# Rescheduling of the late modulation loads and sums, the output-mix tail, and the rope and S5 set-up work across engines

A Trainium2 kernel in raw Bass, reviewed for correctness before it was run.

## The reference

~~~python
import math
import jax, jax.numpy as jnp
from jax import lax
import numpy as np
D_MODEL = 1024
BATCH = 1
SEQ = 512
DEPTH = 1
SSM_CH = 16
D_SSM = 512
SSM_GROUPS = D_SSM // SSM_CH
SSM_STATE = 64
N_HEADS = 8
HEAD_DIM = 64
D_ATTN = N_HEADS * HEAD_DIM
D_MIX = D_SSM + D_ATTN
IDX_HEADS = 8
IDX_DIM = 64
TOPK_MAX = 256
Q_BLOCK = 128
D_FF = 2816
CONV_W = 3
ROPE_THETA = 10000.0
EPS = 1e-6
D_IN_PROJ = D_SSM + 3 * D_ATTN + IDX_HEADS * IDX_DIM + IDX_DIM + IDX_HEADS
kernel_name = "hymba_s5_dsa_convffn_adaln"
def _rmsnorm(x, g):
    xf = x.astype(jnp.float32)
    return xf * lax.rsqrt(jnp.mean(xf * xf, axis=-1, keepdims=True) + EPS) * g.astype(jnp.float32)
def _modulate(xn, shift, scale):
    return xn * (1.0 + scale[:, None, :].astype(jnp.float32)) + shift[:, None, :].astype(jnp.float32)
def _rope(x, pos):
    d = x.shape[-1]
    inv = ROPE_THETA ** (-jnp.arange(0, d, 2, dtype=jnp.float32) / d)
    ang = pos.astype(jnp.float32)[..., None] * inv
    cos = jnp.cos(ang)[:, :, None, :]
    sin = jnp.sin(ang)[:, :, None, :]
    xf = x.astype(jnp.float32)
    x1, x2 = xf[..., : d // 2], xf[..., d // 2:]
    return jnp.concatenate([x1 * cos - x2 * sin, x1 * sin + x2 * cos], axis=-1)
def _s5_mixer(u, log_dt, a_re, a_im, b_re, b_im, c_re, c_im, d_skip, w_glu, b_glu):
    bsz, L, _ = u.shape
    uf = u.astype(jnp.float32).reshape(bsz, L, SSM_GROUPS, SSM_CH)
    dt = jnp.exp(log_dt.astype(jnp.float32))[:, None]
    lr = a_re.astype(jnp.float32)
    li = a_im.astype(jnp.float32)
    mag = jnp.exp(lr * dt)
    lb_re = mag * jnp.cos(li * dt)
    lb_im = mag * jnp.sin(li * dt)
    den = lr * lr + li * li
    nr, ni = lb_re - 1.0, lb_im
    coef_re = (nr * lr + ni * li) / den
    coef_im = (ni * lr - nr * li) / den
    br = b_re.astype(jnp.float32)
    bi = b_im.astype(jnp.float32)
    bb_re = coef_re[..., None] * br - coef_im[..., None] * bi
    bb_im = coef_re[..., None] * bi + coef_im[..., None] * br
    bu_re = jnp.einsum('blgc,gpc->blgp', uf, bb_re)
    bu_im = jnp.einsum('blgc,gpc->blgp', uf, bb_im)
    a_re_t = jnp.broadcast_to(lb_re, bu_re.shape)
    a_im_t = jnp.broadcast_to(lb_im, bu_im.shape)
    def combine(e1, e2):
        a1r, a1i, b1r, b1i = e1
        a2r, a2i, b2r, b2i = e2
        return (a2r * a1r - a2i * a1i,
                a2r * a1i + a2i * a1r,
                a2r * b1r - a2i * b1i + b2r,
                a2r * b1i + a2i * b1r + b2i)
    _, _, xr, xi = lax.associative_scan(combine, (a_re_t, a_im_t, bu_re, bu_im), axis=1)
    y = (jnp.einsum('blgp,gcp->blgc', xr, c_re.astype(jnp.float32))
         - jnp.einsum('blgp,gcp->blgc', xi, c_im.astype(jnp.float32))
         + d_skip.astype(jnp.float32).reshape(SSM_GROUPS, SSM_CH) * uf)
    y = jax.nn.gelu(y.reshape(bsz, L, D_SSM))
    return y * jax.nn.sigmoid(y @ w_glu.astype(jnp.float32) + b_glu.astype(jnp.float32))
def _dsa_mixer(q, k, v, qi, ki, wi):
    bsz, L = q.shape[0], q.shape[1]
    topk = min(TOPK_MAX, L // 4)
    nblk = L // Q_BLOCK
    scale = 1.0 / math.sqrt(HEAD_DIM)
    key_pos = jnp.arange(L, dtype=jnp.int32)
    def to_blocks(t):
        t = t.reshape((bsz, nblk, Q_BLOCK) + t.shape[2:])
        return jnp.moveaxis(t, 1, 0)
    def one_block(args):
        qb, qib, wib, start = args
        qpos = start + jnp.arange(Q_BLOCK, dtype=jnp.int32)
        s_h = jnp.einsum('bthd,bsd->bths', qib, ki)
        s_idx = jnp.einsum('bths,bth->bts', jax.nn.relu(s_h), wib)
        causal = key_pos[None, :] <= qpos[:, None]
        s_idx = jnp.where(causal[None], s_idx, -jnp.inf)
        _, sel = lax.top_k(s_idx, topk)
        valid = sel <= qpos[None, :, None]
        kg = jax.vmap(lambda kk, ii: kk[ii])(k, sel)
        vg = jax.vmap(lambda vv, ii: vv[ii])(v, sel)
        logits = jnp.einsum('bthd,btkhd->bhtk', qb, kg) * scale
        logits = jnp.where(valid[:, None], logits, -jnp.inf)
        p = jax.nn.softmax(logits, axis=-1)
        return jnp.einsum('bhtk,btkhd->bthd', p, vg.astype(jnp.float32))
    starts = jnp.arange(nblk, dtype=jnp.int32) * Q_BLOCK
    out = lax.map(one_block, (to_blocks(q), to_blocks(qi), to_blocks(wi), starts))
    out = jnp.moveaxis(out, 0, 1)
    return out.reshape(bsz, L, D_ATTN)
def _causal_dwconv(h, w, b):
    L = h.shape[1]
    hp = jnp.pad(h, ((0, 0), (CONV_W - 1, 0), (0, 0)))
    out = b.astype(jnp.float32)
    for j in range(CONV_W):
        out = out + w[j].astype(jnp.float32) * hp[:, j:j + L, :]
    return out
def setup_inputs(seed: int = 0) -> dict:
    key = jax.random.key(seed)
    ks = jax.random.split(key, 32)
    f32 = jnp.float32
    nrm = lambda k, shape, s: (jax.random.normal(k, shape, f32) * s)
    Dp = DEPTH
    x = jax.random.normal(ks[0], (BATCH, SEQ, D_MODEL), f32)
    c = jax.random.normal(ks[1], (BATCH, D_MODEL), f32)
    positions = jnp.broadcast_to(jnp.arange(SEQ, dtype=jnp.int32), (BATCH, SEQ))
    w_ada = nrm(ks[2], (Dp, D_MODEL, 6 * D_MODEL), 0.5 * D_MODEL ** -0.5)
    b_ada = nrm(ks[3], (Dp, 6 * D_MODEL), 0.02)
    norm_mix = 1.0 + nrm(ks[4], (Dp, D_MODEL), 0.02)
    w_in = nrm(ks[5], (Dp, D_MODEL, D_IN_PROJ), D_MODEL ** -0.5)
    ssm_log_dt = jax.random.uniform(ks[6], (Dp, SSM_GROUPS), f32, math.log(1e-3), math.log(1e-1))
    ssm_a_re = -0.5 + nrm(ks[7], (Dp, SSM_GROUPS, SSM_STATE), 0.01)
    ssm_a_im = (math.pi * jnp.arange(SSM_STATE, dtype=f32))[None, None, :] + nrm(ks[8], (Dp, SSM_GROUPS, SSM_STATE), 0.01)
    ssm_b_re = nrm(ks[9], (Dp, SSM_GROUPS, SSM_STATE, SSM_CH), (2 * SSM_CH) ** -0.5)
    ssm_b_im = nrm(ks[10], (Dp, SSM_GROUPS, SSM_STATE, SSM_CH), (2 * SSM_CH) ** -0.5)
    ssm_c_re = nrm(ks[11], (Dp, SSM_GROUPS, SSM_CH, SSM_STATE), (2 * SSM_STATE) ** -0.5)
    ssm_c_im = nrm(ks[12], (Dp, SSM_GROUPS, SSM_CH, SSM_STATE), (2 * SSM_STATE) ** -0.5)
    ssm_d = nrm(ks[13], (Dp, D_SSM), 1.0)
    ssm_w_glu = nrm(ks[14], (Dp, D_SSM, D_SSM), D_SSM ** -0.5)
    ssm_b_glu = nrm(ks[15], (Dp, D_SSM), 0.01)
    q_norm = 1.0 + nrm(ks[16], (Dp, HEAD_DIM), 0.02)
    k_norm = 1.0 + nrm(ks[17], (Dp, HEAD_DIM), 0.02)
    out_norm_ssm = 1.0 + nrm(ks[18], (Dp, D_SSM), 0.02)
    out_norm_attn = 1.0 + nrm(ks[19], (Dp, D_ATTN), 0.02)
    w_out = nrm(ks[20], (Dp, D_MIX, D_MODEL), D_MIX ** -0.5)
    norm_ffn = 1.0 + nrm(ks[21], (Dp, D_MODEL), 0.02)
    w_up = nrm(ks[22], (Dp, D_MODEL, 2 * D_FF), D_MODEL ** -0.5)
    conv_w = nrm(ks[23], (Dp, CONV_W, 2 * D_FF), CONV_W ** -0.5)
    conv_b = nrm(ks[24], (Dp, 2 * D_FF), 0.01)
    w_down = nrm(ks[25], (Dp, D_FF, D_MODEL), D_FF ** -0.5)
    return {"x": x, "c": c, "positions": positions, "w_ada": w_ada, "b_ada": b_ada,
            "norm_mix": norm_mix, "w_in": w_in, "ssm_log_dt": ssm_log_dt,
            "ssm_a_re": ssm_a_re, "ssm_a_im": ssm_a_im, "ssm_b_re": ssm_b_re,
            "ssm_b_im": ssm_b_im, "ssm_c_re": ssm_c_re, "ssm_c_im": ssm_c_im,
            "ssm_d": ssm_d, "ssm_w_glu": ssm_w_glu, "ssm_b_glu": ssm_b_glu,
            "q_norm": q_norm, "k_norm": k_norm, "out_norm_ssm": out_norm_ssm,
            "out_norm_attn": out_norm_attn, "w_out": w_out, "norm_ffn": norm_ffn,
            "w_up": w_up, "conv_w": conv_w, "conv_b": conv_b, "w_down": w_down}
def reference(x, c, positions, w_ada, b_ada, norm_mix, w_in, ssm_log_dt, ssm_a_re, ssm_a_im,
              ssm_b_re, ssm_b_im, ssm_c_re, ssm_c_im, ssm_d, ssm_w_glu, ssm_b_glu,
              q_norm, k_norm, out_norm_ssm, out_norm_attn, w_out, norm_ffn, w_up,
              conv_w, conv_b, w_down):
    bsz, L, _ = x.shape
    h = x.astype(jnp.float32)
    cs = jax.nn.silu(c.astype(jnp.float32))
    for l in range(DEPTH):
        mod = cs @ w_ada[l].astype(jnp.float32) + b_ada[l].astype(jnp.float32)
        sh1, sc1, g1, sh2, sc2, g2 = jnp.split(mod, 6, axis=-1)
        hn = _modulate(_rmsnorm(h, norm_mix[l]), sh1, sc1)
        proj = hn @ w_in[l].astype(jnp.float32)
        o = 0
        u = proj[..., o:o + D_SSM]; o += D_SSM
        q = proj[..., o:o + D_ATTN].reshape(bsz, L, N_HEADS, HEAD_DIM); o += D_ATTN
        k = proj[..., o:o + D_ATTN].reshape(bsz, L, N_HEADS, HEAD_DIM); o += D_ATTN
        v = proj[..., o:o + D_ATTN].reshape(bsz, L, N_HEADS, HEAD_DIM); o += D_ATTN
        qi = proj[..., o:o + IDX_HEADS * IDX_DIM].reshape(bsz, L, IDX_HEADS, IDX_DIM); o += IDX_HEADS * IDX_DIM
        ki = proj[..., o:o + IDX_DIM]; o += IDX_DIM
        wi = proj[..., o:o + IDX_HEADS] * (IDX_HEADS ** -0.5 * IDX_DIM ** -0.5)
        y_ssm = _s5_mixer(u, ssm_log_dt[l], ssm_a_re[l], ssm_a_im[l], ssm_b_re[l], ssm_b_im[l],
                          ssm_c_re[l], ssm_c_im[l], ssm_d[l], ssm_w_glu[l], ssm_b_glu[l])
        qr = _rope(_rmsnorm(q, q_norm[l]), positions)
        kr = _rope(_rmsnorm(k, k_norm[l]), positions)
        qir = _rope(qi, positions)
        kir = _rope(ki[:, :, None, :], positions)[:, :, 0, :]
        y_attn = _dsa_mixer(qr, kr, v, qir, kir, wi)
        y_mix = jnp.concatenate([_rmsnorm(y_ssm, out_norm_ssm[l]),
                                 _rmsnorm(y_attn, out_norm_attn[l])], axis=-1)
        h = h + g1[:, None, :] * (y_mix @ w_out[l].astype(jnp.float32))
        hn2 = _modulate(_rmsnorm(h, norm_ffn[l]), sh2, sc2)
        up = _causal_dwconv(hn2 @ w_up[l].astype(jnp.float32), conv_w[l], conv_b[l])
        gate, val = up[..., :D_FF], up[..., D_FF:]
        h = h + g2[:, None, :] * ((jax.nn.gelu(gate) * val) @ w_down[l].astype(jnp.float32))
    return h.astype(x.dtype)
_drawn_inputs = setup_inputs
def setup_inputs(seed=0):
    import zlib
    import numpy as np
    out = dict(_drawn_inputs(seed))
    spreads = {}
    factors = {'norm_mix': 4.404,
     'ssm_log_dt': 34.856,
     'ssm_a_re': 64.0,
     'ssm_a_im': 28.48,
     'ssm_b_re': 45.456,
     'ssm_b_im': 41.576,
     'ssm_c_re': 43.912,
     'ssm_c_im': 40.712,
     'ssm_b_glu': 26.691,
     'q_norm': 8.0,
     'k_norm': 8.0,
     'out_norm_ssm': 25.488,
     'out_norm_attn': 25.868,
     'norm_ffn': 8.0,
     'conv_b': 32.126}
    for name, (base, spread) in spreads.items():
        noise = np.random.default_rng([zlib.crc32(name.encode()), seed]).standard_normal(out[name].shape)
        drawn = base * np.exp(spread * noise) if base else spread * noise
        out[name] = __import__('jax').numpy.asarray(drawn.astype(out[name].dtype))
    for name, factor in factors.items():
        out[name] = (out[name] * factor).astype(out[name].dtype)
    return out
~~~

## The kernel before

This version passed the check below.

Parts that the change does not touch are left out, as marked.

~~~python
import math
from contextlib import ExitStack
import numpy as np
import concourse.bass as bass
from concourse import mybir
F32 = mybir.dt.float32
F32R = mybir.dt.float32r
I32 = mybir.dt.int32
ALU = mybir.AluOpType
ACT = mybir.ActivationFunctionType
AX = mybir.AxisListType.X
P = 128
SEQ, D_MODEL = 512, 1024
TT, KD = SEQ // P, D_MODEL // P
HEADS, HD = 8, 64
HALF = HD // 2
CH, GROUPS, STATE = 16, 32, 64
GP = GROUPS // 2
GH = GP // 2
NG = 2 * GH
CHUNK = 8
NCH = SEQ // CHUNK
TOPK = min(256, SEQ // 4)
D_FF, CONV_W = 2816, 3
FT = D_FF // P
UPS = FT // 2
EPS = 1e-6
ARENA = 30120
UNIT = 2048
TAIL = HD + HEADS
ATT_SCALE = 1.0 / math.sqrt(HD)
WI_SCALE = HEADS ** -0.5 * HD ** -0.5
MAGIC = 12582912.0
RSQRT_GUESS = 1597463007.0
TAKEN = -3.4028234663852886e38
FUTURE = -3.0e38
MASK = -1.0e30
# ... lines 38 to 44 left out
TWO_PI = parts(2 * math.pi, 8, 4)
LN2 = parts(math.log(2.0), 12, 2)
U_QI, U_K, U_Q, U_U, U_V, U_GLU, U_OUT = 0, 2, 4, 6, 8, 10, 11
U_UP = U_OUT + 4
U_DOWN = U_UP + 2 * UPS
UNITS = U_DOWN + FT // 2
ADA_DVE = (8, 6)
X_BANKS = (6, 7, 4)
COLS = {U_U: 0, U_Q: 512, U_K: 1024, U_V: 1536, U_QI: 2048}
ATT_UNITS = TT * HEADS
S5_AT = {0: ("values", 2, 0), 1: ("values", 3, 0), 2: ("V", 0, 0), 3: ("V", 0, 1), 4: ("V", 1, 0), 5: ("V", 1, 1),
         6: ("u", 0, 0), 7: ("lags", 0, 0), 10: ("lags", 1, 0), 11: ("states", 0, 0), 12: ("u", 1, 0), 13: ("states", 1, 0),
         14: ("y", 0, 0), 15: ("y", 1, 0), 18: ("g", 0, 0), 20: ("g", 1, 0),
         21: ("glu", 0, 0), 22: ("glu", 1, 0), 23: ("glu", 2, 0), 24: ("glu", 3, 0)}
LAST_Y = 15
S5_LAST_G = 21
GELU_AT = {17: 0, 20: 1}
ADA_STEPS = {n: 2 for n in range(24, 32)}
GATE2_AT = {1: (0, 1, 2), 2: (0,), 3: (0, 1, 2), 4: (0,)}
GATE2_SUM = 8
SQUARE_AT = {20: (0,), 22: (1,), 24: (4,), 25: (5,), 26: (6,), 27: (7,), 28: (2,)}
ROUNDS = {**{i: 2 for i in range(8)}, **{i: 4 for i in range(8, 12)}, 16: 3, 17: 3, 18: 2, 19: 1, 20: 2, 21: 2, 22: 2, 23: 1}
def top_k_rounds(i):
    t = i // HEADS + 1
    return ((t,),) * ROUNDS.get(i, 0), ((t,) if i < 24 and i % HEADS == 7 else ())
KEEP_BUSY = (*range(8, 24, 2), 28, 30)
OUT_BANK = ((4, 6, 7, 5), (0, 1, 2, 3))
LOGITS = 3
LO_DVE = U_GLU
def layer(nc, x, c, positions, w_ada, b_ada, norm_mix, w_in, ssm_log_dt, ssm_a_re, ssm_a_im, ssm_b_re,
          ssm_b_im, ssm_c_re, ssm_c_im, ssm_d, ssm_w_glu, ssm_b_glu, q_norm, k_norm, out_norm_ssm,
          out_norm_attn, w_out, norm_ffn, w_up, conv_w, conv_b, w_down, inv_freq, out):
    u_dram = nc.dram_tensor("u_dram", (SEQ, 512), F32, kind="Internal").ap()
    y_dram = nc.dram_tensor("y_dram", (SEQ, 512), F32, kind="Internal").ap()
    lag_dram = nc.dram_tensor("lag_dram", (CH, GROUPS, 2 * CHUNK - 1, CH), F32, kind="Internal").ap()
    with ExitStack() as ctx:
        def sb(name, shape, dt=F32, stack=ctx):
            return stack.enter_context(nc.sbuf_tensor(name, shape, dt))
        def sem(name):
            return ctx.enter_context(nc.semaphore(name))
        bank = [ctx.enter_context(nc.psum_tensor(f"bank{i}", [P, 512], F32)) for i in range(8)]
# ... lines 86 to 116 left out
        KEYS = [P * (t + 1) for t in range(TT)]
        KEYS_AT = [sum(KEYS[:t]) for t in range(TT)]
        q_t, k_t = cut(0, 4, SEQ), cut(2048, 4, SEQ)
        v_tok = cut(4096, TT, 512)
        y_attn, y_ssm = cut(6144, TT, 512), cut(8192, TT, 512)
        pre, rot, rot_q = cut(12800, TT, 512), cut(14848, TT, 512), cut(10240, TT, 512)
        tmp = cut(16896, 512)
        ki_rot = cut(17408, 512)
        score = [cut(19880 + KEYS_AT[t], KEYS[t]) for t in range(TT)]
        bias = [cut(21160, P)] + score[1:]
        rope = cut(22440, 6, TT, HD)
        vec_rows = cut(18432, 4, P)
        tail_t = cut(17408, 512)[0:TAIL]
        ki_w = cut(19616, TT, TAIL)
        d_eye = cut(25000, GP, CH)[0:2 * CH]
        b_glu_row = cut(25512, 512)[0:1]
        square_at = [up32[:].rearrange("p a n -> p (a n)"), cut(18944, D_MODEL)]
        ada_first = cut(0, 2, KD, 2, 512)
        ada_first_acc = cut(16384, 2, 2, 512)
        halves = [[cut(a, 2, D_MODEL) for a in (26024, 28072)],
                  [s5_mem[:, a:a + 2048].rearrange("p (k n) -> p k n", k=2) for a in (2048, 6144)],
                  [cut(a, 2, D_MODEL) for a in (0, 2048)], [cut(a, 2, D_MODEL) for a in (4096, 14336)]]
        ada_late = [halves[i] for i in (0, 1, 0, 1, 2, 3)]
        gate2_w = [cut(3072, 4, D_MODEL), cut(7168, 4, D_MODEL)]
        gate1_row, gate2_row = cut(13056, D_MODEL), cut(26024, D_MODEL)
        ada_late_acc = [cut(a, D_MODEL) for a in (12032, 21288, 22440, 25000)]
        logit = cut(10240, LOGITS, 512)
        prob, prob_t = cut(14336, 2, 512), cut(15360, 2, 512)
        lag_w = [cut(16384, 2, GH, CHUNK + 1, CH), cut(12032, 2, GH, CHUNK + 1, CH)]
        turn = cut(8192, 2, GP, NCH)
        s5_b, s5_c = cut(21288, 2, GP, CH), cut(21800, 2, GP, CH)
        power = cut(19072, 2, CHUNK + 1, GP)
        power_neg = cut(22312, CHUNK, GP)
        power_back = cut(19360, 2, CHUNK, GP)
        s5_bb = cut(22440, 2, GP, CH)
# ... lines 152 to 155 left out
        turn_part = [cut(17408, 512), cut(17920, 512)]
        s5_p = cut(18688, 24, GP)
        scan_r = cut(23464, GH, NCH)
        s5_v = [s5_mem[:, a:a + 2048].rearrange("p (g r n) -> p g r n", g=GH, r=2) for a in (0, 2048)]
# ... lines 160 to 211 left out
        S = {n: sem(n) for n in (
# ... lines 213 to 256 left out
        def _(sp):
# ... lines 258 to 273 left out
            w_in_k = w_in[0].rearrange("(k p) n -> p k n", p=P)
            def later_ada(n, parts=(0, 1)):
                a, k0 = 2048 + D_MODEL * (n // 2), 4 * (n % 2)
                for h in parts:
                    load(ada_late[n][h], wa[:, k0 + 2 * h:k0 + 2 * h + 2, a:a + D_MODEL], f"ada_next_loaded{n % 2}")
            for n0 in (U_QI, U_K, U_Q, U_U, U_V):
                for kh in range(2):
                    if n0 == U_QI:
# ... lines 282 to 284 left out
                if n0 == U_QI:
                    sp.wait_ge(S["ada_acc_ready"], 1)
                    load(tail_raw, w_in_k[:, :, 2560:2560 + TAIL], "tail_raw")
                    for i, bsrc in enumerate((ssm_b_re, ssm_b_im)):
                        load(s5_b[:, i], bsrc[0].rearrange("(g q) p h -> (q p) g h", q=2), "s5_loaded")
                if n0 == U_K:
                    sp.wait_ge(S["x_t_ready"], KD)
                    for i, csrc in enumerate((ssm_c_re, ssm_c_im)):
# ... lines 293 to 303 left out
            def out_unit(n):
                unit(U_OUT + n, unit_view(w_raw, U_OUT + n, 4, 512),
                     w_out_k[:, 4 * (n % 2):4 * (n % 2) + 4, 512 * (n // 2):512 * (n // 2) + 512])
            out_unit(0)
# ... lines 308 to 322 left out
            sp.wait_ge(S["s5_state"], 2)
            sp.wait_ge(S["y_mm"], 2)
            later_ada(0, (0,))
            y_load(0)
            sp.wait_ge(S["y_mm"], 4)
            later_ada(0, (1,))
            y_load(1)
            later_ada(1)
            load(gate1_row, b_ada[0, 2048:3072].partition_broadcast(P), "gate1_row")
            out_unit(1)
            sp.wait_ge(S["ada_used"], 1)
            later_ada(2)
            sp.wait_ge(S["ada_used"], 2)
            later_ada(3)
            for t in range(TT):
                load(xh[:, t, :], x[0, t * P:(t + 1) * P, :], "x_again")
            out_unit(2)
            sp.wait_ge(S["y_attn_ready"], TT)
            later_ada(4)
            later_ada(5)
            out_unit(3)
            w_up_k = w_up[0].rearrange("(k p) (s n) -> p k s n", p=P, s=2)
            def up_units(j):
                for kh in range(2):
                    sp.wait_ge(S["lo_ready"], j * 2 + (U_UP + kh - 1))
                    for s in range(2):
                        sp.dma_start(w_raw[:, slot(U_UP + kh), :].rearrange("p (k s n) -> p k s n", k=4, s=2)[:, :, s, :],
                                     w_up_k[:, 4 * kh:4 * kh + 4, s, bass.ds(j * 256, 256)]
                                     ).then_inc(S[f"raw_loaded{slot(U_UP + kh)}"], 16)
            up_units(0)
            sp.wait_ge(S["ada_used"], 6)
            for i in range(2):
                load(gate2_w[i], wa[:, 4 * i:4 * i + 4, 5120:6144], f"ada_next_loaded{i}")
# ... lines 356 to 383 left out
        def _(pool):
            G = nc.gpsimd
            chain = [0]
            def link(ins):
                chain[0] += 1
                ins.then_inc(S["pool_chain"], 1)
                pool.wait_ge(S["pool_chain"], chain[0])
            def lo(slot, width=UNIT):
                nc.gpsimd.tensor_tensor(w_lo[:, slot, 0:width], w_raw[:, slot, 0:width],
                                        w_hi[:, slot, 0:width].bitcast(F32), ALU.subtract).then_inc(S["lo_ready"], 1)
# ... lines 394 to 451 left out
            def s5_rest():
# ... lines 453 to 461 left out
                lb_r, lb_i, den, n1 = (s5_p[:, i] for i in (10, 11, 14, 15))
                pool.wait_ge(S["s5_sin"], 1)
                G.tensor_tensor(lb_r, mag, cos_t, ALU.mult)
                link(G.tensor_tensor(lb_i, mag, sin_t, ALU.mult))
# ... lines 466 to 553 left out
        def _(act):
            chain = [0]
            def link(ins):
                chain[0] += 1
                ins.then_inc(S["act_chain"], 1)
                act.wait_ge(S["act_chain"], chain[0])
            def hi(n, width=UNIT):
                act.wait_ge(S[f"raw_loaded{slot(n)}"], raw_count(n))
                if n >= 2:
# ... lines 563 to 594 left out
            for i in range(2):
                act.dma_start(lag_dram[:, NG * i:NG * (i + 1), 0:CHUNK - 1, :],
                              s5_mem[0:CH, 0:NG * (CHUNK - 1) * CH].rearrange("p (g l h) -> p g l h", g=NG, l=CHUNK - 1)
                              ).then_inc(S["zeros_stored"], 16)
            hi(U_QI)
            act.wait_ge(S["zeros_stored"], 32)
            for k in range(KD):
                if k == 4:
                    hi(U_QI + 1)
                    act.dma_start(pos_i, positions[0].rearrange("(a p) -> p a", p=P), allow_slow_non_contiguous=True
                                  ).then_inc(S["pos_loaded"], 16)
                    load(inv_bc, inv_freq[0].partition_broadcast(P), "bc_loaded")
                    load(gq_bc, q_norm[0].partition_broadcast(P), "bc_loaded")
                    load(gk_bc, k_norm[0].partition_broadcast(P), "bc_loaded")
                    load(b_glu_row, ssm_b_glu, "b_rows_loaded")
                    for q in range(2):
# ... lines 611 to 621 left out
            act.wait_ge(S["angle_ready"], 1)
            nc.scalar.activation(rope[:, 1], rope[:, 3], ACT.Sin).then_inc(S["sin_ready"], 1)
            nc.scalar.activation(rope[:, 0], rope[:, 2], ACT.Sin).then_inc(S["sin_ready"], 1)
            def result(nth, t, dst, s, count):
                act.wait_ge(S[s], count)
# ... lines 627 to 633 left out
                act.wait_ge(S["turned_ready"], 9 + t + 1)
                nc.scalar.activation(q_t[:, :, t * P:(t + 1) * P],
                                     bank[4 + (9 + t) % 2][:].rearrange("p (g t) -> p g t", g=4), ACT.Copy
                                     ).then_inc(S["turned_read"], 1)
            def square(which, t):
                act.wait_ge(S["proj_read"], 4 * (1 + which) + t + 1)
                if which:
                    act.wait_ge(S["sq_used"], t + 1)
                nc.scalar.activation(squared[:, t, :], (pre_q if which else pre)[:, t, :], ACT.Square).then_inc(S["ss_qk_ready"], 1)
            act.wait_ge(S["tail_raw"], 16)
            nc.scalar.activation(tail_hi[:], tail_raw, ACT.Copy).then_inc(S["tail_hi"], 1)
            hi(U_K)
            act.wait_ge(S["s5_angle"], 1)
            nc.scalar.activation(s5_p[:, 8:10], s5_p[:, 6:8], ACT.Sin).then_inc(S["s5_sin"], 1)
            for t in range(TT):
                result(0, t, pre, *(("proj_ready", t + 1) if t < TT - 1 else ("weights_used", U_QI + 2)))
            hi(U_K + 1)
            act.wait_ge(S["tail_mm"], 1)
            nc.scalar.activation(tail_t, bank[7][0:TAIL, :], ACT.Copy).then_inc(S["tail_read"], 1)
            act.wait_ge(S["tail_t"], 1)
            nc.scalar.activation(ki_w, bank[5][:, 0:TT * TAIL].rearrange("p (t n) -> p t n", t=TT), ACT.Copy
                                 ).then_inc(S["tail_t_read"], 1)
            act.wait_ge(S["c_t"], 1)
            for r in range(2):
                for q in range(2):
                    hp = slice(64 * q, 64 * q + 64)
                    nc.scalar.activation(s5_c[hp, r],
                                         bank[6 + r][hp, :].rearrange("p (g q h) -> p g q h", g=GP, q=2)[:, :, q, :],
                                         ACT.Copy, scale=(1.0, -1.0)[r]).then_inc(S["c_t_read"], 1)
            for t in range(TT):
# ... lines 664 to 667 left out
                if t == 2:
                    hi(U_Q)
                    act.wait_ge(S["rot_ready"], 1)
                    result(1, 0, pre, "proj_ready", 3 + 1)
# ... lines 672 to 674 left out
            for t in range(1, TT):
# ... lines 676 to 678 left out
                else:
                    result(1, t, pre, "weights_used", U_K + 2)
                square(0, t)
            hi(U_Q + 1)
            def relus(pair):
                for i in (2 * pair, 2 * pair + 1):
# ... lines 685 to 688 left out
            for pair in range(4):
                relus(pair)
            hi(U_U)
            for t in range(TT):
                if t < TT - 1:
# ... lines 694 to 697 left out
                square(1, t)
            hi(U_U + 1)
            for t in range(TT):
                relus(8 + t)
                act.wait_ge(S["k_rotated"], t + 1)
                for h in range(HEADS):
                    ds = slice(HD * h, HD * h + HD)
                    ins = nc.scalar.activation(rot[:, t, ds], rot[:, t, ds], ACT.Copy, scale=rstd_qk[:, 8 * t + h:8 * t + h + 1])
                ins.then_inc(S["k_scaled"], 1)
            hi(U_V)
            for t in range(TT):
                if t < TT - 1:
                    result(3, t, v_tok, "proj_ready", 3 * 3 + t + 1)
                else:
                    result(3, t, v_tok, "weights_used", U_U + 2)
                    hi(U_V + 1)
                if t >= 1:
                    turned_keys(t - 1)
# ... lines 716 to 729 left out
            def s5(stage, half, part):
# ... lines 731 to 735 left out
                if stage == "glu":
                    t = half
                    act.wait_ge(*((S["glu_mm"], t + 1) if t < TT - 1 else (S["weights_used"], U_GLU + 1)))
                    if t >= 2:
                        act.wait_ge(S["glu_read"], t - 1)
                    nc.scalar.activation(up32[:, t % 2, :], bank[6 + t % 2][:], ACT.Tanh, scale=0.5).then_inc(S["tanh_z"], 1)
                    return
                if stage == "values":
# ... lines 744 to 787 left out
            def square_y(n):
                y, t = (y_ssm, n - TT) if n >= TT else (y_attn, n)
                act.wait_ge(*((S["glu_read"], t + 1) if n >= TT else (S["y_attn_ready"], t + 1)))
                nth = squares_done[0]
                if nth >= 2:
                    act.wait_ge(S["ss_y_ready"], nth - 1)
                nc.scalar.activation(square_to[nth % 2], y[:, t, :], ACT.Square,
                                     accum_out=ss_y[:, (n + TT) % KD:(n + TT) % KD + 1]).then_inc(S["ss_y_ready"], 1)
                squares_done[0] += 1
            def mix_hi(k, b):
                act.wait_ge(S["mix_t"], k + 1)
                nc.scalar.activation(act_hi[:, k, :], bank[b][:], ACT.Copy,
# ... lines 800 to 808 left out
            for i in range(ATT_UNITS):
# ... lines 810 to 814 left out
                    probs(i + 1)
                if i in GELU_AT:
                    half = GELU_AT[i]
                    ns = slice(256 * half, 256 * half + 256)
                    act.wait_ge(S[f"y_loaded{half}"], 16)
                    nc.scalar.activation(y_ssm[:, :, ns], y_ssm[:, :, ns], ACT.Gelu_apprx_tanh).then_inc(S["gelu_ready"], 1)
                if i in S5_AT:
                    s5(*S5_AT[i])
                if i == 3:
                    hi(U_GLU)
                if i == 5:
                    hi(U_OUT)
                if i == 30:
                    hi(U_OUT + 1)
                for n in SQUARE_AT.get(i, ()):
                    square_y(n)
            turned_probs(ATT_UNITS - 1)
            for k in range(4):
                mix_hi(k, 6 + k % 2)
            square_y(3)
            for k in range(4, KD):
                mix_hi(k, 2 + k % 2)
            def square_h(nb, t):
                n = 4 * nb + t
                act.wait_ge(S["h_ready"], n + 1)
                if n >= 2:
                    act.wait_ge(S["ss_h_ready"], n - 1)
                nc.scalar.activation(h_square_to[n % 2], xh[:, t, 512 * nb:512 * nb + 512], ACT.Square,
                                     accum_out=ss_h[:, n:n + 1]).then_inc(S["ss_h_ready"], 1)
            def scale_h(t):
                act.wait_ge(S["rstd_h_ready"], 1 if t == 1 else 2)
                nc.scalar.activation(hn[:, t, :], xh[:, t, :], ACT.Copy, scale=rstd_h[:, t:t + 1]).then_inc(S["hn_ready"], 1)
            def modulate(k, src, cols, nth, ready):
# ... lines 848 to 851 left out
                ins.then_inc(S[ready], 1)
            hi(U_OUT + 2)
            for t in range(TT):
                square_h(0, t)
            hi(U_OUT + 3)
            hi(U_UP)
            for t in range(3):
                square_h(1, t)
            scale_h(1)
            square_h(1, 3)
            act.wait_ge(S["mod2_ready"], 1)
            act.wait_ge(S["weights_used"], U_OUT + 4)
            for k in range(KD):
                act.wait_ge(S["hn_t"], k + 1)
                modulate(k, bank[5 + k % 3][:, 0:3 * P], slice(0, 3 * P), k, "hn_read")
                if k == 1:
                    hi(U_UP + 1)
                if k == 2:
                    scale_h(3)
# ... lines 871 to 902 left out
        def _(dve):
            V = nc.vector
# ... lines 905 to 951 left out
            V.tensor_copy(vec_rows[32:32 + GP, 3, :].rearrange("g (q p) -> g q p", q=2),
                          dt_rows[32:32 + GP, :].unsqueeze(2).broadcast_to([GP, 2, 64])).then_inc(S["dt_spread"], 1)
            def ada(half, ks):
                for k in ks:
# ... lines 956 to 966 left out
            ada(0, range(8))
            def lo(n):
                dve.wait_ge(S["hi_ready"], n + 1)
                V.tensor_tensor(w_lo[:, slot(n), :], w_raw[:, slot(n), :], w_hi[:, slot(n), :].bitcast(F32), ALU.subtract
                                ).then_inc(S["lo_ready"], 1)
            def late_ada(n, steps=range(4)):
                acc = ada_late_acc[n // 2]
                for k in steps:
# ... lines 975 to 980 left out
                    else:
                        link(V.scalar_tensor_tensor(acc, src, s, acc, ALU.mult, ALU.add),
                             "ada_used" if k == 3 else "dve_chain")
            def first_mod(half):
                ks = slice(4 * half, 4 * half + 4)
# ... lines 986 to 996 left out
            link(V.tensor_copy(mod_pre[:].rearrange("p v k -> p (v k)"), vec_cols[:, C_BADA:C_BADA + 2 * KD]))
            lo(U_QI)
            first_mod(0)
            def split(k, s, ready):
# ... lines 1001 to 1005 left out
            lr, li, ldt = (vec_cols[:, a:a + GP] for a in (C_ARE, C_AIM, C_LDT))
            dt_, mag, th, cth, kk, k1, tc, ts, snt, cst = (s5_p[:, i] for i in range(10))
            ang_s, ang_c = s5_p[:, 6], s5_p[:, 7]
            sin_t, cos_t = s5_p[:, 8], s5_p[:, 9]
            lb_r, lb_i, cf_r, cf_i, den, n1, n2, ur, ui, r8, w1, w2, w3, w4 = (s5_p[:, i] for i in range(10, 24))
            for k in range(KD):
                split(k, "x_t_read", "act_in_ready")
                if k < 3:
                    ada(1, range(2 * k, 2 * k + 2))
                elif k == 3:
                    lo(U_QI + 1)
                    dve.wait_ge(S["pos_loaded"], 16)
                    dve.wait_ge(S["bc_loaded"], 48)
                    link(V.tensor_copy(pos_f, pos_i))
                    ang = rope[:, 3]
                    for i in range(2):
                        link(V.tensor_tensor(ang[:, :, HALF * i:HALF * (i + 1)], pos_f.unsqueeze(2).broadcast_to([P, TT, HALF]),
                                             inv_bc.unsqueeze(1).broadcast_to([P, TT, HALF]), ALU.mult))
                    reduce_angle(ang, rope[:, 4])
                    cos_angle(rope[:, 2], ang, "angle_ready")
                    first_mod(1)
            exp(dt_, ldt, kk, k1, w1)
            link(V.tensor_tensor(w2, lr, dt_, ALU.mult))
            dve.wait_ge(S["tail_hi"], 1)
            signal(V.tensor_tensor(tail_lo[:], tail_raw, tail_hi[:].bitcast(F32), ALU.subtract), "tail_lo")
            exp(mag, w2, kk, k1, w1)
            lo(U_K)
            link(V.tensor_tensor(den, lr, lr, ALU.mult))
            link(V.tensor_tensor(w1, li, li, ALU.mult))
            link(V.tensor_tensor(den, den, w1, ALU.add))
            link(V.reciprocal(den, den))
            link(V.tensor_tensor(ang_s, li, dt_, ALU.mult))
            reduce_angle(ang_s, kk)
            cos_angle(ang_c, ang_s, "s5_angle")
            dve.wait_ge(S["sin_ready"], 2)
            link(V.tensor_scalar(rope[:, 1, :, 0:HALF], rope[:, 1, :, 0:HALF], -1.0, None, ALU.mult))
            for i, g in ((2, gq_bc), (4, gk_bc)):
                link(V.tensor_tensor(rope[:, i], rope[:, 0], g.unsqueeze(1).broadcast_to([P, TT, HD]), ALU.mult))
                for a in range(2):
                    link(V.tensor_tensor(rope[:, i + 1, :, HALF * a:HALF * (a + 1)], rope[:, 1, :, HALF * a:HALF * (a + 1)],
                                         g[:, HALF * (1 - a):HALF * (2 - a)].unsqueeze(1).broadcast_to([P, TT, HALF]),
                                         ALU.mult))
            def rotate(src, dst, tab, t, heads, s):
                cos, sin = rope[:, tab, t, :], rope[:, tab + 1, t, :]
                sh = src.rearrange("p (h d) -> p h d", h=heads)
                dh = dst.rearrange("p (h d) -> p h d", h=heads)
                th = tmp[:, 0:heads * HD].rearrange("p (h d) -> p h d", h=heads)
                V.tensor_tensor(dh, sh, cos.unsqueeze(1).broadcast_to([P, heads, HD]), ALU.mult)
                for a in range(2):
                    o = slice(HALF * a, HALF * (a + 1))
                    w = slice(HALF * (1 - a), HALF * (2 - a))
                    ins = V.tensor_tensor(th[:, :, o], sh[:, :, w],
                                          sin[:, o].unsqueeze(1).broadcast_to([P, heads, HALF]), ALU.mult)
                link(ins)
                link(V.tensor_tensor(dst, dst, tmp[:, 0:heads * HD], ALU.add), s)
            def query_lo(t):
                ts = slice(t * P, (t + 1) * P)
                dve.wait_ge(S["index_hi_ready"], t + 1)
                signal(V.tensor_tensor(qi_lo[:, :, ts], bank[4 + t % 2][:].rearrange("p (g t) -> p g t", g=4),
                                       qi_hi[:, :, ts].bitcast(F32), ALU.subtract), "turned_read")
            for t in range(TT):
                dve.wait_ge(S["proj_read"], t + 1)
                rotate(pre[:, t, :], rot[:, t, :], 0, t, HEADS, "rot_ready")
            lo(U_K + 1)
            query_lo(0)
            dve.wait_ge(S["tail_t_read"], 1)
            link(V.tensor_scalar(wi[:], ki_w[:, :, HD:TAIL], WI_SCALE, None, ALU.mult))
            for t in range(TT):
                rotate(ki_w[:, t, 0:HD], ki_rot[:, P * t:P * t + HD], 0, t, 1, "dve_chain")
            signal(V.tensor_copy(ki_rot.rearrange("p (t a d) -> p t a d", t=TT, a=2)[:, :, 1, :],
                                 ki_rot.rearrange("p (t a d) -> p t a d", t=TT, a=2)[:, :, 0, :]), "rot_ready")
            query_lo(1)
            query_lo(2)
            lo(U_Q)
            query_lo(3)
            dve.wait_ge(S["index_hi_ready"], 5)
            signal(V.tensor_tensor(ki_lo[:], bank[4][:], ki_hi[:].bitcast(F32), ALU.subtract), "turned_read")
            def score_pair(pair):
# ... lines 1084 to 1102 left out
            def head_sums(which):
# ... lines 1104 to 1108 left out
                w = slice(32 * which, 32 * which + 32)
                link(V.tensor_scalar(ss_qk[:, w], ss_qk[:, w], 1 / HD, EPS, ALU.mult, ALU.add))
                rsqrt(rstd_qk[:, w], ss_qk[:, w], work[:, 0:32])
            def norm_rotate(which, t):
# ... lines 1113 to 1116 left out
            score_pair(0)
            lo(U_Q + 1)
            score_pair(1)
            for t in range(TT):
                norm_rotate(0, t)
                score_pair(2 + t)
            lo(U_U)
            score_pair(6)
            score_pair(7)
            score_pair(8)
            lo(U_U + 1)
            score_pair(9)
            head_sums(1)
# ... lines 1130 to 1132 left out
            norm_rotate(1, 1)
            lo(U_V)
            norm_rotate(1, 2)
            norm_rotate(1, 3)
# ... lines 1137 to 1200 left out
            def gated(t):
                dve.wait_ge(S["tanh_z"], t + 1)
                signal(V.scalar_tensor_tensor(y_ssm[:, t, :], up32[:, t % 2, :], 1.0, y_ssm[:, t, :], ALU.add, ALU.mult),
                       "glu_read")
            def mix_lo(k, b):
                dve.wait_ge(S["mix_t_read"], k + 1)
                signal(V.scalar_tensor_tensor(act_lo[:, k, :], bank[b][:], vec_cols[:, C_NSSM + k:C_NSSM + k + 1],
                                              act_hi[:, k, :].bitcast(F32), ALU.mult, ALU.subtract), "mix_in")
            def norm_y(w, y, scale):
                ws = slice(4 * w, 4 * w + 4)
                link(V.tensor_scalar(ss_y[:, ws], ss_y[:, ws], scale * scale / 512, EPS, ALU.mult, ALU.add))
# ... lines 1212 to 1214 left out
                for t in range(TT):
                    signal(V.tensor_scalar(y[:, t, :], y[:, t, :], rstd_y[:, 4 * w + t:4 * w + t + 1], None, ALU.mult),
                           "yn_ready")
            ada_at = [0]
            for i in range(0, ATT_UNITS, 2):
                logits(i)
                logits(i + 1)
                for j in (i, i + 1):
# ... lines 1223 to 1228 left out
                    for back in (1, 2):
# ... lines 1230 to 1233 left out
                            for step in range(3):
                                scan(half, step)
                        elif stage == "g" and back == 1 and half == 0:
                            g_lo(0)
                            g_lo(1)
                        elif stage == "glu" and back == 2:
                            gated(half)
                    for _ in range(ADA_STEPS.get(j, 0)):
                        late_ada(ada_at[0] // 4, (ada_at[0] % 4,))
                        ada_at[0] += 1
            dve.wait_ge(S["ss_y_ready"], 7)
            norm_y(0, y_ssm, 0.5)
            mix_lo(0, 6)
            mix_lo(1, 7)
            heads_out(TT - 1)
            mix_lo(2, 6)
            mix_lo(3, 7)
            dve.wait_ge(S["lo_ready"], U_OUT + 1)
            lo(U_OUT + 1)
            dve.wait_ge(S["ss_y_ready"], 8)
            norm_y(1, y_attn, 1)
            for k in range(4, KD):
                mix_lo(k, 2 + k % 2)
            dve.wait_ge(S["gate1_sum"], 1)
            dve.wait_ge(S["gate1_row"], 16)
            for nb in range(2):
                ns = slice(512 * nb, 512 * nb + 512)
                link(V.tensor_tensor(gate1_row[:, ns], bank[nb][:], gate1_row[:, ns], ALU.add), "gate1_read")
            late_ada(4)
            lo(U_OUT + 2)
            dve.wait_ge(S["x_again"], 16 * TT)
            def residual(src, gate, t, nb, ready):
                ns = slice(512 * nb, 512 * nb + 512)
                link(V.tensor_tensor(up32[:, t % 2, :], src[:], gate[:, ns], ALU.mult))
                signal(V.tensor_tensor(xh[:, t, ns], up32[:, t % 2, :], xh[:, t, ns], ALU.add), ready)
            def mixed(nb, t):
                dve.wait_ge(*((S["out_mm"], 3 * nb + t + 1) if t < TT - 1 else (S["weights_used"], U_OUT + 2 * nb + 2)))
                if t >= 2:
                    dve.wait_ge(S["h_ready"], 4 * nb + t - 1)
                residual(bank[OUT_BANK[nb][t]], gate1_row, t, nb, "h_ready")
            def rstd_of_h(tiles):
                n = len(tiles)
# ... lines 1276 to 1280 left out
            for t in range(TT):
                mixed(0, t)
            lo(U_OUT + 3)
            late_ada(5)
            lo(U_UP)
            for t in range(3):
                mixed(1, t)
# ... lines 1288 to 1308 left out
            def convolved(j, steps):
                for q in range(4):
# ... lines 1311 to 1319 left out
                    if q in steps:
                        late_ada(6 + gate2_at[0] // 4, (gate2_at[0] % 4,))
                        gate2_at[0] += 1
                for q in range(2):
# ... lines 1324 to 1351 left out
        def _(pe):
            T = nc.tensor
# ... lines 1354 to 1554 left out
            def s5(stage, half, part):
# ... lines 1556 to 1564 left out
                if stage == "glu":
# ... lines 1566 to 1570 left out
                    elif t >= 2:
                        pe.wait_ge(S["tanh_z"], t - 1)
                    wh, wl = unit_view(w_hi, U_GLU, 4, 512), unit_view(w_lo, U_GLU, 4, 512)
                    ts = slice(t * P, (t + 1) * P)
# ... lines 1575 to 1661 left out
            pe.wait_ge(S["turned_read"], 13)
            def mix(k, b):
                y = y_ssm if k < 4 else y_attn
                for t in range(TT):
                    ins = flip(bank[b][:, t * P:(t + 1) * P], y[:, t, (k % 4) * P:(k % 4 + 1) * P])
# ... lines 1667 to 1670 left out
                if i < ATT_UNITS:
                    if i in KEEP_BUSY:
                        keep_busy(i)
                    logits(i)
                    logits(i + 1)
                for j in (i - 2, i - 1):
                    if j in S5_AT:
                        s5(*S5_AT[j])
                    if 0 <= j < ATT_UNITS:
                        turn_probs(j)
                    if 0 <= j - 1 < ATT_UNITS:
                        values(j - 1)
            pe.wait_ge(S["ada_used"], 2)
            for nb in range(2):
                ins = T.matmul(bank[nb][:], ones[:], ada_late_acc[0][:, 512 * nb:512 * nb + 512], start=True, stop=True)
            ins.then_inc(S["gate1_sum"], 1)
            pe.wait_ge(S["tanh_z"], 4)
            pe.wait_ge(S["yn_ready"], 4)
            mix(0, 6)
            mix(1, 7)
            for k in (2, 3):
                pe.wait_ge(S["mix_in"], k - 1)
                mix(k, 6 + k % 2)
            def out_product(n, t):
                wh, wl = unit_view(w_hi, U_OUT + n, 4, 512), unit_view(w_lo, U_OUT + n, 4, 512)
                ts = slice(t * P, (t + 1) * P)
                nb, kh = n // 2, n % 2
                for i in range(4):
                    k = 4 * kh + i
                    if nb == 0:
                        pe.wait_ge(S["mix_in"], k + 1)
                    ins = mm3(bank[OUT_BANK[nb][t]][:], act_hi[:, k, ts], act_lo[:, k, ts], wh[:, i, :], wl[:, i, :],
# ... lines 1703 to 1707 left out
            pe.wait_ge(S["y_attn_ready"], 3)
            pe.wait_ge(S["lo_ready"], U_OUT + 1)
            out_product(0, 0)
            out_product(0, 1)
            pe.wait_ge(S["yn_ready"], 8)
            mix(4, 2)
            mix(5, 3)
            out_product(0, 2)
            for k in (6, 7):
                pe.wait_ge(S["mix_in"], k - 1)
                mix(k, 2 + k % 2)
            out_product(0, 3)
            for n in (1, 2, 3):
                pe.wait_ge(S["lo_ready"], U_OUT + n + 1)
                if n == 2:
                    pe.wait_ge(S["gate1_read"], 2)
                for t in range(TT):
                    if n >= 2 and t == TT - 1:
                        pe.wait_ge(S["ada_used"], 2 * n)
                        pe.wait_ge(S["h_ready"], 1)
                        for i in (2 * n - 4, 2 * n - 3):
# ... lines 1729 to 1791 left out
            with pe.Fori(1, GATE2_SUM) as j:
                up(j)
            pe.wait_ge(S["ada_used"], 8)
            for i in range(2):
                ins = T.matmul(bank[6 + i][:], ones[:], ada_late_acc[3][:, 512 * i:512 * i + 512], start=True, stop=True)
# ... lines 1797 to 1833 left out
INPUTS = ["x", "c", "positions", "w_ada", "b_ada", "norm_mix", "w_in", "ssm_log_dt", "ssm_a_re", "ssm_a_im",
          "ssm_b_re", "ssm_b_im", "ssm_c_re", "ssm_c_im", "ssm_d", "ssm_w_glu", "ssm_b_glu", "q_norm", "k_norm",
          "out_norm_ssm", "out_norm_attn", "w_out", "norm_ffn", "w_up", "conv_w", "conv_b", "w_down"]
def kernel(**inputs):
# ... lines 1838 to 1843 left out
    for name, a in given:
        a = np.ascontiguousarray(a)
        arrays[f"in_{name}"] = a
        args.append(nc.dram_tensor(f"in_{name}", a.shape, mybir.dt.from_np(a.dtype), kind="ExternalInput").ap())
    out = nc.dram_tensor("out", (1, SEQ, D_MODEL), F32, kind="ExternalOutput").ap()
# ... lines 1849 to 1852 left out
~~~

## The change

The change moves work off the busiest stretches of each engine. The late adaLN weight sums start earlier, at attention unit 21, and only blocks 0 to 2 stay inside the attention loop. Block 3 moves behind the gate-1 sum and uses the buffer pair of blocks 0 and 2, so that it no longer shares memory with the mix operands. The reload of `x`, the S5 sine, the q/k rope tables, the split of output unit 1, and the order of mix, squares and norms are shifted so that dependent engines wait less.

~~~diff
--- before.py
+++ after.py
@@ -58,9 +58,9 @@
          21: ("glu", 0, 0), 22: ("glu", 1, 0), 23: ("glu", 2, 0), 24: ("glu", 3, 0)}
 LAST_Y = 15
 S5_LAST_G = 21
 GELU_AT = {17: 0, 20: 1}
-ADA_STEPS = {n: 2 for n in range(24, 32)}
+ADA_STEPS = {21: 1, 22: 1, 23: 1, 24: 3, 25: 2, 26: 2, 27: 2}
 GATE2_AT = {1: (0, 1, 2), 2: (0,), 3: (0, 1, 2), 4: (0,)}
 GATE2_SUM = 8
 SQUARE_AT = {20: (0,), 22: (1,), 24: (4,), 25: (5,), 26: (6,), 27: (7,), 28: (2,)}
 ROUNDS = {**{i: 2 for i in range(8)}, **{i: 4 for i in range(8, 12)}, 16: 3, 17: 3, 18: 2, 19: 1, 20: 2, 21: 2, 22: 2, 23: 1}
@@ -135,9 +135,9 @@
         ada_first_acc = cut(16384, 2, 2, 512)
         halves = [[cut(a, 2, D_MODEL) for a in (26024, 28072)],
                   [s5_mem[:, a:a + 2048].rearrange("p (k n) -> p k n", k=2) for a in (2048, 6144)],
                   [cut(a, 2, D_MODEL) for a in (0, 2048)], [cut(a, 2, D_MODEL) for a in (4096, 14336)]]
-        ada_late = [halves[i] for i in (0, 1, 0, 1, 2, 3)]
+        ada_late = [halves[i] for i in (0, 1, 0, 0, 2, 3)]
         gate2_w = [cut(3072, 4, D_MODEL), cut(7168, 4, D_MODEL)]
         gate1_row, gate2_row = cut(13056, D_MODEL), cut(26024, D_MODEL)
         ada_late_acc = [cut(a, D_MODEL) for a in (12032, 21288, 22440, 25000)]
         logit = cut(10240, LOGITS, 512)
@@ -331,12 +331,12 @@
             load(gate1_row, b_ada[0, 2048:3072].partition_broadcast(P), "gate1_row")
             out_unit(1)
             sp.wait_ge(S["ada_used"], 1)
             later_ada(2)
-            sp.wait_ge(S["ada_used"], 2)
-            later_ada(3)
             for t in range(TT):
                 load(xh[:, t, :], x[0, t * P:(t + 1) * P, :], "x_again")
+            sp.wait_ge(S["ada_used"], 3)
+            later_ada(3)
             out_unit(2)
             sp.wait_ge(S["y_attn_ready"], TT)
             later_ada(4)
             later_ada(5)
@@ -642,13 +642,13 @@
                 nc.scalar.activation(squared[:, t, :], (pre_q if which else pre)[:, t, :], ACT.Square).then_inc(S["ss_qk_ready"], 1)
             act.wait_ge(S["tail_raw"], 16)
             nc.scalar.activation(tail_hi[:], tail_raw, ACT.Copy).then_inc(S["tail_hi"], 1)
             hi(U_K)
-            act.wait_ge(S["s5_angle"], 1)
-            nc.scalar.activation(s5_p[:, 8:10], s5_p[:, 6:8], ACT.Sin).then_inc(S["s5_sin"], 1)
             for t in range(TT):
                 result(0, t, pre, *(("proj_ready", t + 1) if t < TT - 1 else ("weights_used", U_QI + 2)))
             hi(U_K + 1)
+            act.wait_ge(S["s5_angle"], 1)
+            nc.scalar.activation(s5_p[:, 8:10], s5_p[:, 6:8], ACT.Sin).then_inc(S["s5_sin"], 1)
             act.wait_ge(S["tail_mm"], 1)
             nc.scalar.activation(tail_t, bank[7][0:TAIL, :], ACT.Copy).then_inc(S["tail_read"], 1)
             act.wait_ge(S["tail_t"], 1)
             nc.scalar.activation(ki_w, bank[5][:, 0:TT * TAIL].rearrange("p (t n) -> p t n", t=TT), ACT.Copy
@@ -823,16 +823,17 @@
                 if i == 3:
                     hi(U_GLU)
                 if i == 5:
                     hi(U_OUT)
-                if i == 30:
-                    hi(U_OUT + 1)
                 for n in SQUARE_AT.get(i, ()):
                     square_y(n)
             turned_probs(ATT_UNITS - 1)
-            for k in range(4):
+            for k in range(2):
                 mix_hi(k, 6 + k % 2)
             square_y(3)
+            for k in (2, 3):
+                mix_hi(k, 6 + k % 2)
+            hi(U_OUT + 1)
             for k in range(4, KD):
                 mix_hi(k, 2 + k % 2)
             def square_h(nb, t):
                 n = 4 * nb + t
@@ -1038,14 +1039,8 @@
             reduce_angle(ang_s, kk)
             cos_angle(ang_c, ang_s, "s5_angle")
             dve.wait_ge(S["sin_ready"], 2)
             link(V.tensor_scalar(rope[:, 1, :, 0:HALF], rope[:, 1, :, 0:HALF], -1.0, None, ALU.mult))
-            for i, g in ((2, gq_bc), (4, gk_bc)):
-                link(V.tensor_tensor(rope[:, i], rope[:, 0], g.unsqueeze(1).broadcast_to([P, TT, HD]), ALU.mult))
-                for a in range(2):
-                    link(V.tensor_tensor(rope[:, i + 1, :, HALF * a:HALF * (a + 1)], rope[:, 1, :, HALF * a:HALF * (a + 1)],
-                                         g[:, HALF * (1 - a):HALF * (2 - a)].unsqueeze(1).broadcast_to([P, TT, HALF]),
-                                         ALU.mult))
             def rotate(src, dst, tab, t, heads, s):
                 cos, sin = rope[:, tab, t, :], rope[:, tab + 1, t, :]
                 sh = src.rearrange("p (h d) -> p h d", h=heads)
                 dh = dst.rearrange("p (h d) -> p h d", h=heads)
@@ -1065,10 +1060,17 @@
                                        qi_hi[:, :, ts].bitcast(F32), ALU.subtract), "turned_read")
             for t in range(TT):
                 dve.wait_ge(S["proj_read"], t + 1)
                 rotate(pre[:, t, :], rot[:, t, :], 0, t, HEADS, "rot_ready")
-            lo(U_K + 1)
+                if t == 1:
+                    lo(U_K + 1)
             query_lo(0)
+            for i, g in ((2, gq_bc), (4, gk_bc)):
+                link(V.tensor_tensor(rope[:, i], rope[:, 0], g.unsqueeze(1).broadcast_to([P, TT, HD]), ALU.mult))
+                for a in range(2):
+                    link(V.tensor_tensor(rope[:, i + 1, :, HALF * a:HALF * (a + 1)], rope[:, 1, :, HALF * a:HALF * (a + 1)],
+                                         g[:, HALF * (1 - a):HALF * (2 - a)].unsqueeze(1).broadcast_to([P, TT, HALF]),
+                                         ALU.mult))
             dve.wait_ge(S["tail_t_read"], 1)
             link(V.tensor_scalar(wi[:], ki_w[:, :, HD:TAIL], WI_SCALE, None, ALU.mult))
             for t in range(TT):
                 rotate(ki_w[:, t, 0:HD], ki_rot[:, P * t:P * t + HD], 0, t, 1, "dve_chain")
@@ -1242,26 +1244,25 @@
                         late_ada(ada_at[0] // 4, (ada_at[0] % 4,))
                         ada_at[0] += 1
             dve.wait_ge(S["ss_y_ready"], 7)
             norm_y(0, y_ssm, 0.5)
-            mix_lo(0, 6)
-            mix_lo(1, 7)
             heads_out(TT - 1)
-            mix_lo(2, 6)
-            mix_lo(3, 7)
+            for k in range(4):
+                mix_lo(k, 6 + k % 2)
+            dve.wait_ge(S["ss_y_ready"], 8)
+            norm_y(1, y_attn, 1)
             dve.wait_ge(S["lo_ready"], U_OUT + 1)
             lo(U_OUT + 1)
-            dve.wait_ge(S["ss_y_ready"], 8)
-            norm_y(1, y_attn, 1)
             for k in range(4, KD):
                 mix_lo(k, 2 + k % 2)
             dve.wait_ge(S["gate1_sum"], 1)
             dve.wait_ge(S["gate1_row"], 16)
             for nb in range(2):
                 ns = slice(512 * nb, 512 * nb + 512)
                 link(V.tensor_tensor(gate1_row[:, ns], bank[nb][:], gate1_row[:, ns], ALU.add), "gate1_read")
+            late_ada(3)
+            lo(U_OUT + 2)
             late_ada(4)
-            lo(U_OUT + 2)
             dve.wait_ge(S["x_again"], 16 * TT)
             def residual(src, gate, t, nb, ready):
                 ns = slice(512 * nb, 512 * nb + 512)
                 link(V.tensor_tensor(up32[:, t % 2, :], src[:], gate[:, ns], ALU.mult))
@@ -1679,16 +1680,16 @@
                     if 0 <= j < ATT_UNITS:
                         turn_probs(j)
                     if 0 <= j - 1 < ATT_UNITS:
                         values(j - 1)
+            pe.wait_ge(S["tanh_z"], 4)
+            pe.wait_ge(S["yn_ready"], 4)
+            mix(0, 6)
+            mix(1, 7)
             pe.wait_ge(S["ada_used"], 2)
             for nb in range(2):
                 ins = T.matmul(bank[nb][:], ones[:], ada_late_acc[0][:, 512 * nb:512 * nb + 512], start=True, stop=True)
             ins.then_inc(S["gate1_sum"], 1)
-            pe.wait_ge(S["tanh_z"], 4)
-            pe.wait_ge(S["yn_ready"], 4)
-            mix(0, 6)
-            mix(1, 7)
             for k in (2, 3):
                 pe.wait_ge(S["mix_in"], k - 1)
                 mix(k, 6 + k % 2)
             def out_product(n, t):
~~~

## The check

The check is the build for the chip, then a run in the instruction-level simulator with its race detector on. The run must end, and the outputs must be finite and agree with the reference within bounds. The ways it can end:

A. it passes
B. a data race: two accesses to the same memory (SBUF, PSUM or DRAM) that nothing orders, a PSUM bank conflict among them
C. a semaphore race: a wait that different increments can meet, or an increment or clear that is not ordered with a wait and can change what the wait sees
D. deadlock or hang: instructions wait on each other for ever, whether the build finds the cycle, the simulator stops, or the run times out
E. NaN or inf turns up in an output or on the way
F. wrong values: finite, but they differ from the reference by more than the check allows
G. a read of memory that was never written or still holds another tile's data, or an access out of bounds
H. the build refuses the kernel: no space, an operand or instruction that the hardware rules do not allow, or a check of the builder such as low-precision accumulation
I. the chip stops the program with an error

## The review, before the run

**Step counts.** `ADA_STEPS` now sums to 1+1+1+3+2+2+2 = 12, which is blocks 0, 1 and 2 with four steps each. Block 0 ends at j=24, block 1 at 25 and block 2 at 27. `late_ada(3)`, `(4)` and `(5)` follow the loop. `ada_used` still reaches 4 and 6 for the PE waits `2 * n`. Counts are right.

**Buffers of the late blocks.** Block 3 now uses `halves[0]` (26024..30120), as block 2 does. SP issues it after `sp.wait_ge(S["ada_used"], 3)`, so block 2 has been read. Block 4 uses 0..4096. Block 5 uses 4096..6144 and 14336..16384, still behind `y_attn_ready` TT. The memory is safe.

**Semaphore of the late blocks (least trusted).** `later_ada` increments `ada_next_loaded{n % 2}`, so blocks 1, 3 and 5 share `ada_next_loaded1`. Each block is two loads, so full totals are 32, 64 and 96. The exact wait in `late_ada` is not shown, but block 3 must need 64.

Before the change, block 3 was consumed inside the attention loop. That came ahead of `heads_out(TT - 1)`, the last `y_attn_ready`. SP's `sp.wait_ge(S["y_attn_ready"], TT)` before `later_ada(4)` and `later_ada(5)` therefore proved that DVE had passed the block-3 wait.

Now DVE runs `heads_out(TT - 1)`, four `mix_lo`, `norm_y(1, ...)`, `lo(U_OUT + 1)`, four more `mix_lo`, the gate-1 sum, and only then `late_ada(3)`. SP issues block 3, then `out_unit(2)`, passes `y_attn_ready` TT, and issues block 5. Nothing in that path waits for block 3's loads or their consumer. The slot wait of `out_unit(2)` concerns only an earlier weight unit.

Four loads can thus be outstanding on `ada_next_loaded1`. From 32, a value of 64 may be block 3 complete, block 5 complete, or 16 engine increments from each. Issue order on SP does not settle it. The Trainium skill's page "DMA: Bandwidth & Descriptors" says completion is not FIFO per issuing engine, and that two DMAs in flight on one semaphore can satisfy a wait meant for the first. Block 3 probably lands first in time, but no edge says so.

The even side is sound: block 2 follows `ada_used` 1, and block 4 follows `ada_used` 3.

**`x_again` moved earlier.** It now follows `ada_used` 1 instead of 2. SP has already waited for `y_mm` 4, so the S5 products are done. The placement of `xh` is not shown, so a small alias risk remains.

**Mix tail.** `square_y(3)` needs `y_attn_ready` 4. DVE reaches that after `norm_y(0, ...)`, with no `mix_lo` in front. `mix(2, 6)` needs `mix_in` 1, and DVE supplies it after `heads_out`. `norm_y(1, ...)` needs `ss_y_ready` 8, which ACT posts before `mix_hi(2)`. `lo(U_OUT + 1)` needs `hi_ready` 13, which ACT posts after `mix_hi(3)`. There is no cycle. DVE still waits for `lo_ready` U_OUT+1 before its own increment, so Pool and DVE increments stay ordered.

**Gate-1 sum.** It writes banks 0 and 1 later on PE, behind `yn_ready` 4. That is a stronger order than before.

**Rope tables.** `rope[:, 1]` is still negated before any rotation. Tables 2 to 5 are built before `norm_rotate`. They are also built before the key rotations, the last readers of tables 0 and 1, so an existing guard on `s5_bb` at 22440 still covers them. An alias of `gq_bc` or `gk_bc` cannot be seen.

**`lo(U_K + 1)` at t == 1.** It waits for `hi_ready` 4. ACT posts that after the four `result(0, t)` copies, which depend on PE and not on rotations 2 and 3. No deadlock.

**S5 sine.** It moves behind `hi(U_K + 1)`. Only Pool's `s5_rest` is seen to wait for it, and ACT's path there needs nothing from that point of Pool.

**Numerics, shapes, capacity.** The arithmetic and operands are unchanged, and no memory is added.

Chances: A 19%, B 9%, C 63%, D 3%, E 1%, F 2%, G 2%, H 1%, I 0%.

Forecast: C.

## The result

The version failed with a semaphore race.

~~~text
SemaphoreRace: DVE (I-2486) waits for semaphore $144 ada_next_loaded1 >= 64, which can be met by SP (I-154) (incremented it to 48), SP (I-155) (incremented it to 64) and also by SP (I-161) (incremented it to 80), SP (I-162) (incremented it to 96): on hardware the wait may pass after either.
~~~

## The repair

A later version passed the same check. Against the failing version:

~~~diff
--- before.py
+++ after.py
@@ -333,20 +333,21 @@
             sp.wait_ge(S["ada_used"], 1)
             later_ada(2)
             for t in range(TT):
                 load(xh[:, t, :], x[0, t * P:(t + 1) * P, :], "x_again")
             sp.wait_ge(S["ada_used"], 3)
             later_ada(3)
             out_unit(2)
             sp.wait_ge(S["y_attn_ready"], TT)
             later_ada(4)
+            out_unit(3)
+            sp.wait_ge(S["ada_used"], 4)
             later_ada(5)
-            out_unit(3)
             w_up_k = w_up[0].rearrange("(k p) (s n) -> p k s n", p=P, s=2)
             def up_units(j):
                 for kh in range(2):
                     sp.wait_ge(S["lo_ready"], j * 2 + (U_UP + kh - 1))
                     for s in range(2):
                         sp.dma_start(w_raw[:, slot(U_UP + kh), :].rearrange("p (k s n) -> p k s n", k=4, s=2)[:, :, s, :],
                                      w_up_k[:, 4 * kh:4 * kh + 4, s, bass.ds(j * 256, 256)]
                                      ).then_inc(S[f"raw_loaded{slot(U_UP + kh)}"], 16)
             up_units(0)
~~~

## Why

**The fault.** `later_ada` counts each load on `f"ada_next_loaded{n % 2}"`, so blocks 1, 3 and 5 share `ada_next_loaded1`. Each block is two loads of 16. Block 1 brings the semaphore to 32, block 3 to 48 and 64, and block 5 to 80 and 96. These totals match the message: I-154 and I-155 are block 3's two loads, I-161 and I-162 are block 5's. The DVE wait for `>= 64` is block 3's wait in `late_ada(3)`.

That wait is sound if block 5 cannot be issued before DVE has passed it. In the passing version `ADA_STEPS = {n: 2 for n in range(24, 32)}` gave 16 steps, so all of block 3 was consumed inside the attention loop. On DVE the call `heads_out(TT - 1)` comes after the loop. SP's `sp.wait_ge(S["y_attn_ready"], TT)`, ahead of `later_ada(4)` and `later_ada(5)`, therefore also stood behind block 3's wait. This takes `heads_out` as the source of the last `y_attn_ready`; its body is left out, but both check results agree with it.

The new table gives 12 steps, blocks 0 to 2 only. `late_ada(3)` now stands after `heads_out(TT - 1)`, both norms, the `mix_lo` calls, `lo(U_OUT + 1)` and the gate-1 sum. SP can do the following while DVE is still on its way there:

1. It passes `ada_used` 3 and issues block 3.
2. It issues `out_unit(2)` and passes `y_attn_ready` TT.
3. It issues blocks 4 and 5.

Four loads can then be outstanding on one semaphore. From 32, the value 64 can come from block 3, from block 5 or from a mixture; the tool names both pairs of loads as able to meet the wait. SP's program order fixes only the order of issue.

The even semaphore does not have the fault. Block 2 is issued after `ada_used` 1 and block 4 after `ada_used` 3, each behind the use of the previous block of that parity.

**The repair.** The line that removes the race is `sp.wait_ge(S["ada_used"], 4)` ahead of `later_ada(5)`. The last step of each block increments `ada_used`, so 4 is reached by block 3's last step, after DVE has passed the wait for 64. Block 5 cannot contribute to that wait any more. This is a cure, since it adds a real order between the consumer of block 3 and the loads of block 5.

Moving `out_unit(3)` ahead of that wait does not create the order. Its effect is to keep the last output weights from being held behind DVE's work on block 3. The body of `unit` is left out. By the rule that `up_units` shows, unit n waits for `lo_ready` n - 1, so `out_unit(3)` would wait for 13, which is `lo(U_OUT + 1)`. DVE executes that before `late_ada(3)`, so the move alone would leave the race (not run). The added wait without the move should also pass the check, only later in time (not run).

The `halves` remapping, the moved `x` loads, the S5 sine, the rope tables and the reordering of mix and norms are all untouched by the repair. None of them appears in the message.

**Not settled.** The failing run stops at this report. It does not show whether block 5's increments ever arrived before block 3's data, nor whether the output values would have been wrong.

## On a chip

It could do harm: the Trainium skill's page "DMA: Bandwidth & Descriptors" says that completion is not FIFO per issuing engine and records stale reads on trn2 when two DMAs in flight shared one semaphore. By the code, `late_ada(3)` could then sum whatever `halves[0]` still held, such as block 2's weights, into the second shift vector without any error. How often it would happen is not shown; block 3 is issued ahead of block 5, with `out_unit(2)` and block 4 between them.

## The review in hindsight

The review named the cause and the letter. The deciding step was to ask what had kept the loads of equal parity apart before the change. It found that `y_attn_ready` TT had done so only because block 3 was consumed ahead of `heads_out(TT - 1)`. It then placed `late_ada(3)` after that call and concluded that "Nothing in that path waits for block 3's loads or their consumer."

Of the totals it worked out, 64 and 96 are in the tool's message and 32 follows from the 48 there; the wait it inferred for block 3, 64, is in the message too, although the wait itself is in lines left out. Checking the even semaphore separately and finding it sound limited the fault to blocks 3 and 5, which is where the repair adds its wait.

## What to carry to other kernels

When a consumer moves later in its engine's program, list every semaphore wait elsewhere that stood for "the consumer is past this point", even if it waits for something with another name. For loads that alternate over two semaphores, check for each load that the wait on the previous load of the same parity, or that load's completion, is ordered before its issue. Issue order on one queue does not give that order. A wait, before the next load of that parity, for the completion count that the previous load's consumer reaches gives it; the repair uses such a wait, and its run passed the check.
